# A change to a kernel

A Trainium2 kernel in raw Bass. Each change is traced through the code before it is run; then its result is given, and at the end why.

## The inputs

From the reference program:

~~~python
D_MODEL = 1024
BATCH = 1
SEQ = 1024
DEPTH = 1
N_MIXERS = 2
N_HYENA_LAYERS = (DEPTH + N_MIXERS - 1) // N_MIXERS
N_NA_LAYERS = DEPTH // N_MIXERS
GRID_W = 64
RMS_EPS = 1e-6
HY_SHORT_CONV = 3
HY_EMB_DIM = 33
HY_N_BANDS = (HY_EMB_DIM - 1) // 2
HY_FILTER_WIDTH = 64
HY_FAST_DECAY_PCT = 0.3
HY_SLOW_DECAY_PCT = 1.5
HY_DECAY_TARGET = 1e-2
NA_HEADS = 16
NA_HEAD_DIM = D_MODEL // NA_HEADS
NA_KH = 8
NA_KW = 16
FFN_HIDDEN = -(-8 * D_MODEL // (3 * 256)) * 256
CTX_LEN = 256
GLA_HEADS = 4
GLA_DK = 128
GLA_DV = 256
GLA_KW = GLA_HEADS * GLA_DK
GLA_VW = GLA_HEADS * GLA_DV
GATE_RANK = 16
GATE_NORM = 16.0
CHUNK = 64
ROPE_BASE = 10000.0
POOL_WINDOWS = (2, 4, 8, 16)
POOL_GROUPS = 4
POOL_W = D_MODEL
POOL_GW = POOL_W // POOL_GROUPS
EPS = 1e-6
IN_SPLITS = (GLA_KW, GLA_KW, GLA_VW, GLA_VW, GATE_RANK, GATE_RANK, POOL_W, POOL_W, D_MODEL, D_MODEL)
D_IN = 2 * GLA_KW + 2 * GLA_VW + 2 * GATE_RANK + 2 * POOL_W + 2 * D_MODEL
_drawn_inputs = setup_inputs
def setup_inputs(seed=0):
    out = dict(first_inputs(seed))
    for name, value in second_inputs(seed + 1).items():
        if name != "x":
            out[name + "_2"] = value
    return out
def setup_inputs(seed=0):
    import zlib
    import numpy as np
    out = dict(_drawn_inputs(seed))
    spreads = {}
    factors = {'norm_mix': 2.866,
     'norm_ffn': 10.955,
     'norm_final': 7.892,
     'hy_b_in': 3.208,
     'hy_conv_b': 3.071,
     'hy_f_b1': 8.0,
     'hy_f_b2': 8.0,
     'hy_f_b3': 8.0,
     'hy_f_freq': 8.0,
     'hy_decay': 3.054,
     'b_mod_2': 4.713,
     'hy_b_out': 8.0,
     'ctx_2': 3.375,
     'gla_norm_g_2': 5.334,
     'pool_scale_2': 5.01}
    for name, (base, spread) in spreads.items():
        noise = np.random.default_rng([zlib.crc32(name.encode()), seed]).standard_normal(out[name].shape)
        drawn = base * np.exp(spread * noise) if base else spread * noise
        out[name] = __import__('jax').numpy.asarray(drawn.astype(out[name].dtype))
    for name, factor in factors.items():
        out[name] = (out[name] * factor).astype(out[name].dtype)
    return out
~~~

## The kernel

This version passes the check below. Parts that the changes do not touch are left out, as marked.

~~~python
from contextlib import ExitStack
import numpy as np
import concourse.bass as bass
from concourse import mybir
F32 = mybir.dt.float32
F32R = mybir.dt.float32r
ACT = mybir.ActivationFunctionType
ALU = mybir.AluOpType
ds = bass.ds
P = 128
D = 1024
T = 1024
KT = D // P
TC = 256
F = 2816
FPARTS = (8, 8, 6)
EPS = 1e-6
HEADS, DK, DV = 4, 128, 256
# ... lines 19 to 24 left out
HALF = N1 // 2
GROUPS = 16
POOL_WINDOWS = (2, 4, 8, 16)
PAD = 8
# ... lines 29 to 77 left out
PHASES = [("mlp0", 1, 0), ("zin0", 1, 1), ("norm1", 1, 0), ("zin1", 1, 1), ("mlp1", 1, 0), ("zin2", 1, 1),
# ... lines 79 to 83 left out
for _p, _ups in enumerate(UPS):
    for _u, (_name, _trips) in enumerate(_ups):
        PHASES += [(_name, 4 * _trips, 4 * _trips)]
        if len(_ups) > 1:
            PHASES += [(("normc", "normcb")[_u], 1, 0)]
    PHASES += [(f"down{_p}", 8, 8)]
MOD_AT = {}
for _j in range(4):
    MOD_AT[0, _j // 2, _j % 2] = range(3 * _j, 3 * _j + 3)
# ... lines 93 to 100 stand in the diff
    J0[_name], N0[_name] = _j, _n_
    _j += _jobs
    _n_ += _pan
NSPLIT = _n_
NPANELS = NSPLIT + GROUPS
V_PANEL = N0["heads"] + 3
assert N0["wout"] % 2 == 0
# ... lines 108 to 114 stand in the diff
class Steps:
    def __init__(self, eng, sem):
        self.eng, self.sem, self.n, self.base = eng, sem, 0, 0
# ... lines 118 to 120 left out
    def wait(self, but=0):
        self.eng.wait_ge(self.sem, self.base + (self.n - but))
    def link(self, ins):
        self.do(ins)
        self.wait()
    def enter(self, i, per):
        self.base, self.start = i * per, self.n
    def leave(self, trips, per):
        assert self.n - self.start == per, (self.n - self.start, per)
        self.base, self.n = 0, self.start + trips * per
def program(nc, d, out):
    ctx = ExitStack()
    with ctx:
# ... lines 134 to 136 left out
        def sem(name):
            return ctx.enter_context(nc.semaphore(name))
# ... lines 139 to 144 left out
        RH = o_wl + 8192
        RA = RH + 65536
        RX = RA + 65536
        RT = RX + 32768
        assert o_small + 568 <= o_raw and RT + 18880 <= nc.sbuf_usable_end
        K = 1024
# ... lines 151 to 153 left out
        mod = at("mod", [P, 24, 2], o_small + 32)
        mgs = at("mgs", [P, 8, 2], o_small + 224)
        macc = at("macc", [P, 8, 2], o_small + 288)
        nv, nr, nq = (at(f"n{x}", [P, 16], o_small + 352 + 64 * k) for k, x in enumerate("vrq"))
        nc_ = at("nctx", [P, 3, 2], o_small + 544)
        cv, cr, cq = (nc_[:, k, :] for k in range(3))
        gfm = at("gfm", [P, 8], o_small)
        wraw = at("wraw", [P, 2, 8, P], o_raw)
        whi = at("whi", [P, 2, 8, P], o_wh, F32R)
        wlo = at("wlo", [P, 2, 8, P], o_wl, F32R)
        H = at("H", [P, 2, KT, T], RH, F32R)
        A = at("A", [P, 2, KT, T], RA, F32R)
        X = at("X", [P, KT, T], RX)
        TT = [at(f"T{i}", [P, T], RT + 4 * K * i) for i in range(4)]
# ... lines 168 to 185 left out
        S = at("S", [P, KT, T], RA)
# ... lines 187 to 204 left out
        HC = [at("HCH", [P, KT, TC], RA + 24 * K, F32R), at("HCL", [P, KT, TC], RA + 56 * K, F32R)]
        QT = at("QT", [P, T], RA)
# ... lines 207 to 211 left out
        ROT = [at("ROTQ", [P, T], RA + 32 * K), at("ROTK", [P, T], RA + 36 * K)]
# ... lines 213 to 217 left out
        LRT = at("LRT", [48, T + TC], RA + 51 * K)
# ... lines 219 to 237 left out
        XN = at("XN", [P, KT, T], RA)
        ps = [ctx.enter_context(nc.psum_tensor(f"ps{s}", [P, 2 * 512], F32)) for s in range(4)]
# ... lines 240 to 251 left out
        hi_made, split_made = sem("hi_made"), sem("split_made")
        panel_done, aux_done = sem("panel_done"), sem("aux_done")
        evac = [sem(f"evac{s}") for s in range(4)]
        act_chain, dve_chain = sem("act_chain"), sem("dve_chain")
        ended = {e: sem(f"ended_{e}") for e in ("pe", "act", "dve")}
        def slot(phase, u):
            return (J0[phase] + u) % 4
        def turn(phase, u, i=0, per=0):
            return (J0[phase] + u) // 4 + i * (per // 4)
# ... lines 261 to 277 left out
        def steady(eng):
            eng.sem_inc(waited, 1)
# ... lines 280 to 288 left out
        n1, n2 = NormSems("mix", tiles=False), NormSems("ffn", tiles=False)
        n3, ncx, n4 = NormSems("x2"), NormSems("ctx"), NormSems("fin2", split=False)
        nf1 = NormSems("fin", chain=False, split=False)
# ... lines 292 to 302 left out
        spec_gm, spec_g, spec_xm, spec_y, spec_inv, spec_ev = (
            sem(f"spec_{x}") for x in ("gm", "g", "xm", "y", "inv", "ev"))
# ... lines 305 to 314 left out
            return y_out[g % 3], 16 * (g // 3 + 1)
        def y_rows(g):
            b = 64 * (g % 2) + 32 * (g // 8) + g // 2 % 4
# ... lines 318 to 323 stand in the diff
        dif_made, exp_made, qk_made = sem("dif_made"), sem("exp_made"), sem("qk_made")
        key_hi_used = sin_made
        kdc_made, colexp = sem("kdc_made"), sem("colexp")
# ... lines 327 to 342 left out
        def vcol(name, j=0):
            return vec[:, ds(VEC[name] + j, 1)]
# ... lines 345 to 352 left out
        def aux_at(h, a):
            return h * HA + (A0["heads"] + a)
        def evac_at(h, u):
# ... lines 356 to 362 stand in the diff
            def begin(u):
                free("heads", u, h, HJ)
            n0 = N0["heads"]
            pe.wait_ge(wup_in, h * 16 + 16)
            for u in range(2):
                begin(u)
                for c in range(2):
                    last = mm(p(u)[:, c * 512:(c + 1) * 512], wup_h[32 * u:32 * u + 16, :],
                              LRT[32 * u:32 * u + 16, c * 512:(c + 1) * 512], start=True, stop=True)
                last.then_inc(aux_done, 1)
            begin(2)
            for u in range(2):
# ... lines 375 to 386 stand in the diff
                    for a, w in parts:
                        last = mm(p(5)[:, 0:TC], w[:, (n0 + 1) % 2, k, :], operand(HC, a, k, 0, TC),
                                  start=(k == 0 and a == 0 and w is whi), stop=(k == KT - 1 and w is wlo))
                last.then_inc(panel_done if parts[0][1] is wlo else key_hi_used, 1)
            def values(u, act, tiles, t0):
                begin(u)
                for pair in (((0, 2), (1, 3)) if tiles == 4 else ((0,), (1,))):
                    for parts in (((0, whi), (1, whi)), ((0, wlo),)):
                        if u == 8 and parts[0][1] is wlo:
                            pe.wait_ge(split_made, h * HP + (n0 + 4))
# ... lines 397 to 403 left out
            pe.wait_ge(hi_made, h * HP + (n0 + 4))
            values(8, H, 4, 0).then_inc(aux_done, 1)
            values(9, H, 4, 4).then_inc(aux_done, 1)
            values(10, HC, 2, 0).then_inc(panel_done, 2)
# ... lines 408 to 442 left out
            def projection(u, n):
                pe.wait_ge(split_made, h * HP + (n0 + n + 1))
                begin(u)
                panel_mm(p(u), (n0 + n) % 2, H, T, 8).then_inc(panel_done, 1)
# ... lines 447 to 461 left out
            for c in range(NCH):
                last = mm(p(26)[:, c:c + 1], chunk(TT[2], c), ones[:, 0:1], start=True, stop=True)
            last.then_inc(aux_done, 1)
            pe.wait_ge(split_made, h * HP + (n0 + HP))
            begin(27)
            panel_mm(p(27), (n0 + HP - 1) % 2, H, T, 8, part=range(KT // 2))
            pe.wait_ge(o_r, h + 1)
            for c in range(NCH):
# ... lines 470 to 489 stand in the diff
                A_(KDC[:, u, :], p(2)[:, u * 512:u * 512 + TC], ACT.Abs, bias=vcol(("b_gf", "b_gb")[u], h)
                   ).then_inc(gate_abs, 1)
            act.wait_ge(gate_abs, h * 4 + 4)
            ch.link(A_(KDC[:, :, :], KDC[:, :, :], ACT.Exp, scale=-1.0))
            A_(KDC[:, :, :], KDC[:, :, :], ACT.Ln, bias=1.0).then_inc(gate_ln, 1)
            act.wait_ge(panel_done, h * HP + (N0["heads"] + 1))
            copied(3, QT[:, :], p(3)[:, :], scale=DK ** -0.5)
            def swap(e, src):
                act.wait_ge(ga_out[e], h * 16 + 16)
                act.wait_ge(evac[slot("heads", 3 + e)], evac_at(h, 3 + e))
                for o in range(0, P, 64):
# ... lines 501 to 517 stand in the diff
            act.wait_ge(exp_made, h * 5 + 2)
            act.wait_ge(dif_made, h * 4 + 2)
            A_(TT[0][:, :], TT[3][:, :], ACT.Exp, scale=inv).then_inc(exp_made, 1)
            act.wait_ge(exp_made, h * 5 + 3)
            A_(TT[3][:, :], TT[3][:, :], ACT.Exp, scale=-inv).then_inc(exp_made, 1)
            act.wait_ge(dif_made, h * 4 + 3)
            A_(KDC[:, :, :], KDC[:, :, :], ACT.Exp, scale=-inv).then_inc(exp_made, 1)
            swap(1, KTt)
            act.wait_ge(dif_made, h * 4 + 4)
            for dr in range(2):
                mid, end = ((CH // 2 - 1, CH - 1), (CH // 2, 0))[dr]
                A_(col[dr][:, 10:18], BB[dr][:, mid::CH], ACT.Exp, scale=inv).then_inc(colexp, 1)
                A_(col[dr][:, 20:28], BB[dr][:, end::CH], ACT.Exp, scale=inv).then_inc(colexp, 1)
                A_(col[dr][:, 28:30], BBC[:, dr, end::CH], ACT.Exp, scale=inv).then_inc(colexp, 1)
                A_(col[dr][:, 30:40], dcol[dr][:, :], ACT.Exp, scale=inv).then_inc(colexp, 1)
            act.wait_ge(aux_done, aux_at(h, 5))
            act.wait_ge(x_spilled, 16)
            copied(8, V[:, 0:4, :].rearrange("p c v -> p (c v)"), p(8)[:, :])
            act.wait_ge(aux_done, aux_at(h, 6))
            copied(9, V[:, 4:8, :].rearrange("p c v -> p (c v)"), p(9)[:, :])
            act.wait_ge(panel_done, h * HP + (N0["heads"] + 4))
            copied(10, VC[:, :, :].rearrange("p c v -> p (c v)"), p(10)[:, 0:2 * DV])
            act.wait_ge(aux_done, aux_at(h, 7))
# ... lines 541 to 545 left out
            for u, dr, chunks in STATE_JOBS:
                act.wait_ge(aux_done, aux_at(h, u - 4))
                for c in chunks:
                    i_ = A_(SR[dr][:, c + (1, -1)[dr], :], p(u)[:, (c % 4) * DV:(c % 4 + 1) * DV], ACT.Copy,
                            scale=col[dr][:, 30 + c:31 + c])
                i_.then_inc(evac[slot("heads", u)], 1)
            for e in range(2):
                act.wait_ge(panel_done, h * HP + (N0["heads"] + 5 + e))
                A_(SZA[e][:, :], p(21 + e)[:, :], ACT.Silu).then_inc(evac[slot("heads", 21 + e)], 1)
            for e in range(2):
                act.wait_ge(aux_done, aux_at(h, 17 + e))
# ... lines 557 to 560 left out
            def gate_a(e):
                u = 25 + 2 * e
                act.wait_ge(panel_done, h * HP + (N0["heads"] + 7 + e))
                A_(SGA[e][:, :], p(u)[:, :], ACT.Sigmoid).then_inc(evac[slot("heads", u)], 1)
                act.wait_ge(evac[slot("heads", u)], evac_at(h, u))
                act.dma_start(gad[ds(h * 2 + e, 1), :, :].rearrange("k p t -> (k p) t"), SGA[e][:, :]
                              ).then_inc(ga_out[e], 16)
            gate_a(0)
            act.wait_ge(o_var, h + 1)
            ch.link(A_(nr[:, 0:8], nv[:, 0:8], ACT.Ln))
            A_(nr[:, 0:8], nr[:, 0:8], ACT.Exp, scale=-0.5).then_inc(o_r0, 1)
# ... lines 572 to 578 stand in the diff
            def ev(u):
                return evac[slot("heads", u)]
            def by_chunk(t):
                return t.rearrange("p (c j) -> p c j", j=CH)
# ... lines 583 to 590 stand in the diff
            for c in range(NCH):
                ch.do(V_.tensor_tensor_scan(chunk(BB[0], c), ones, chunk(TT[1], c), 0.0, ALU.mult, ALU.add))
            dve.wait_ge(gate_abs, h * 4 + 2)
            V_.tensor_scalar(TT[3][:, :], p(1)[:, :], vcol("b_gb", h), 0.0, ALU.add, ALU.min).then_inc(ev(1), 1)
            dve.wait_ge(ev(1), evac_at(h, 1))
            dve.wait_ge(gate_ln, h * 3 + 2)
# ... lines 597 to 602 left out
            dve.wait_ge(gate_abs, h * 4 + 4)
            for u in range(2):
                i_ = V_.tensor_scalar(BBC[:, u, :], p(2)[:, u * 512:u * 512 + TC], vcol(("b_gf", "b_gb")[u], h), 0.0,
                                      ALU.add, ALU.min)
                if u:
                    i_.then_inc(ev(2), 1)
            dve.wait_ge(ev(2), evac_at(h, 2))
            dve.wait_ge(gate_ln, h * 3 + 3)
# ... lines 611 to 728 left out
        def _(sp):
# ... lines 730 to 743 left out
            def panels(lo, hi):
                assert lo >= 2 and (hi - lo) % 2 == 0
                with sp.Fori(0, (hi - lo) // 2) as i:
                    for u in range(2):
                        n = lo + u + i * 2
                        sp.wait_ge(split_made, n - 1)
                        panel(n, (lo + u) % 2)
# ... lines 751 to 864 left out
            def mixed_panels(lo, hi):
                for n in range(lo, hi):
                    for f in loads.get(n, ()):
                        modp(f)
                    sp.wait_ge(split_made, n - 1)
# ... lines 870 to 873 left out
            sp.wait_ge(panel_done, N0["down0"] + 8)
            conditions()
            modp(12)
            modp(13)
            mixed_panels(N0["up1"] + 2, N0["down1"] + 2)
# ... lines 879 to 888 stand in the diff
            sp.wait_ge(panel_done, n)
            sp.dma_start(COS[:, :], d["cos"]).then_inc(rot_in, 16)
            n = N0["heads"] + 1
            xsv = xs.rearrange("(k p) t -> p k t", p=P)
            def head_stores(h):
                sp.wait_ge(aux_done, aux_at(h, 3))
                sp.dma_start(wup_h[:, :], d["wup"][:, ds(h * DK + DK, DK)]).then_inc(wup_in, 16)
                for e in range(2):
                    sp.wait_ge(on_made, h * 2 + (e + 1))
                    sp.dma_start(ond[ds(h * 2 + e, 1), :, :].rearrange("k p t -> (k p) t"), OE[e][:, :]
                                 ).then_inc(on_out[e], 16)
# ... lines 900 to 909 stand in the diff
                for u in range(HP):
                    sp.wait_ge(split_made, h * HP + (n + u - 1))
                    panel(h * HP + (n + u), (n + u) % 2)
                head_stores(h)
            n += HP * (HEADS - 1)
            panels(n, n + HP)
            n += HP
            sp.wait_ge(split_made, n - 1)
            panel(n, n % 2)
            sp.wait_ge(aux_done, aux_at(HEADS, 0))
# ... lines 920 to 925 left out
        def _(pool):
            for s in range(2):
                pool.wait_ge(raw_in[s], 16)
                nc.gpsimd.tensor_copy(whi[:, s, :, :], wraw[:, s, :, :]).then_inc(hi_made, 1)
                pool.wait_ge(hi_made, s + 1)
                nc.gpsimd.tensor_tensor(wlo[:, s, :, :], wraw[:, s, :, :], whi[:, s, :, :].bitcast(F32), ALU.subtract
                                        ).then_inc(split_made, 1)
# ... lines 933 to 970 left out
        def _(pe):
            mm = nc.tensor.matmul
            def free(phase, u, i=0, per=0):
                q = turn(phase, u, i, per)
                if not (isinstance(q, int) and q == 0):
                    pe.wait_ge(evac[slot(phase, u)], q)
            def panel_mm(p, ws, act, width, nk, ready=None, order=range(KT), part=range(KT)):
                last = None
                step = min(512, width)
                for q, k in enumerate(order[:nk]):
                    if q not in part:
                        continue
                    if ready is not None:
                        pe.wait_ge(ready[0], ready[1] + q + 1)
                    for w, a in ((whi, 0), (whi, 1), (wlo, 0)):
                        for c in range(width // step):
                            last = mm(p[:, c * step:(c + 1) * step], w[:, ws, k, :],
                                      operand(act, a, k, c * step, step),
start=(q == 0 and w is whi and a == 0), stop=(q == nk - 1 and w is wlo))
                return last
            def panel_jobs(phase, trips, act, nk=8, ready=None, per=4, order=range(KT)):
                n0 = N0[phase]
# ... lines 993 to 997 left out
            def norm_sums(phase, *accs, width=T):
                free(phase, 0)
                j = 0
                for acc, n, full in accs:
                    pe.wait_ge(n.acc, full)
                    for c in range(width // P):
                        last = mm(ps[slot(phase, 0)][:, j:j + 1], acc[:, c * P:(c + 1) * P], ones[:, 0:1],
                                  start=True, stop=True)
                        j += 1
                last.then_inc(aux_done, 1)
            def norm_spread(phase, n, r, width=T):
                pe.wait_ge(n.r, 1)
                for c in range(width // P):
                    last = mm(ps[slot(phase, 0)][:, c * P:(c + 1) * P], r[:, c:c + 1].to_broadcast([P, P]), ident,
                              start=True, stop=True)
                last.then_inc(n.rb, 1)
# ... lines 1014 to 1184 left out
            def output(u, part=range(KT)):
# ... lines 1186 to 1190 left out
                if part[-1] == KT - 1:
                    last.then_inc(panel_done, 1)
# ... lines 1193 to 1204 left out
            for p, nf in enumerate(FPARTS):
                for u, (up_, trips) in enumerate(UPS[p]):
                    panel_jobs(up_, trips, H)
                    if len(UPS[p]) > 1:
                        if u == 0:
                            norm_sums("normc", (cxacc, ncx, KT + 2), width=TC)
                        else:
                            free("normcb", 0)
# ... lines 1213 to 1232 stand in the diff
                for u in range(4):
                    n = N0["pool"] + 4 * g + u
                    pe.wait_ge(split_made, n + 1)
                    free("pool", 6 * g + u)
                    panel_mm(ps[slot("pool", 6 * g + u)], n % 2, H, T, 8).then_inc(panel_done, 1)
                pe.wait_ge(pool_in, 32 * (g + 1))
                for m in range(2):
                    free("pool", 6 * g + 4 + m)
                    for k in range(2):
                        pe.wait_ge(pd_made, 2 * g + k + 1)
                        for c in range(2):
                            last = mm(ps[slot("pool", 6 * g + 4 + m)][:, c * 512:(c + 1) * 512],
                                      wpl[:, k, m * P:(m + 1) * P], pd[k][:, c * 512:(c + 1) * 512],
                                      start=(k == 0), stop=(k == 1))
# ... lines 1247 to 1252 stand in the diff
        @block.scalar
        def _(act):
            A_ = nc.scalar.activation
# ... lines 1256 to 1259 left out
            def rsqrt(n, w=8, v=nv, r=nr):
                act.wait_ge(n.var, 1)
                ch.link(A_(r[:, 0:w], v[:, 0:w], ACT.Ln))
                A_(r[:, 0:w], r[:, 0:w], ACT.Exp, scale=-0.5).then_inc(n.r0, 1)
            def norm_hi(n, hi, shift, ring=TT):
                for k in range(KT):
                    act.wait_ge(n.h, k + 1)
                    A_(hi(k), ring[k % 2][:, :], ACT.Identity, bias=shift(k)).then_inc(n.hi, 1)
            def h_hi(k):
                return H[:, 0, k, :]
            def gained_hi(n, src, dst, gain):
                A_(dst, src, ACT.Copy, scale=gain).then_inc(n.hi, 1)
# ... lines 1272 to 1300 left out
            def decays(m):
# ... lines 1302 to 1304 left out
                for r in range(2):
                    i_ = A_(tap[m % 4][:, r * 512:(r + 1) * 512], dec[:, r * 512:(r + 1) * 512], ACT.Exp,
                            scale=tcol[:, r, 0, m:m + 1], bias=tcol[:, r, 1, m:m + 1])
# ... lines 1308 to 1448 left out
            with act.Fori(0, 2) as i:
                for u in range(4):
                    e = i * 4 + u
                    act.wait_ge(evac[slot("down2", u)], turn("down2", u, i, 4) + 1)
                    act.wait_ge(nf1.acc, e + 1)
                    steady(act)
                    x = X[:, ds(e, 1), :].rearrange("p a t -> p (a t)")
                    A_(TT[0][:, :], x, ACT.Square).then_inc(nf1.sq, 1)
# ... lines 1457 to 1474 stand in the diff
            for q, t in enumerate(O_ORDER):
                if q == 2:
                    act.wait_ge(on_made, 2 * HEADS)
# ... lines 1478 to 1484 left out
                A_(A[:, 0, t, :], src[:, :], ACT.Copy).then_inc(za_hi, 1)
# ... lines 1486 to 1489 left out
                if q == 3:
                    for u in range(2):
                        act.wait_ge(ga_out[u], 16 * (HEADS + 1))
# ... lines 1493 to 1540 left out
            xsv = xs.rearrange("(k p) t -> p k t", p=P)
# ... lines 1542 to 1550 left out
        def _(dve):
# ... lines 1552 to 1571 left out
            def norm_tiles(n, phase, src, gain, hi=None, lo=None, shift=None, ring=TT, width=T):
                r = ps[slot(phase, 0)][:, 0:width]
                def low(k):
                    dve.wait_ge(n.hi, k + 1)
                    V_.scalar_tensor_tensor(out=lo(k), in0=ring[k % 2][:, :], scalar=shift(k), in1=hi(k).bitcast(F32),
                                            op0=ALU.add, op1=ALU.subtract).then_inc(n.lo, 1)
                dve.wait_ge(n.rb, 1)
                for k in range(KT):
                    if k >= 2 and hi is not None:
                        dve.wait_ge(n.lo, k - 1)
                    V_.scalar_tensor_tensor(out=src(k) if hi is None else ring[k % 2][:, :], in0=src(k),
                                            scalar=gain(k), in1=r, op0=ALU.mult, op1=ALU.mult).then_inc(n.h, 1)
                    if k and hi is not None:
                        low(k - 1)
                dve.wait_ge(n.h, KT)
                dve.sem_inc(evac[slot(phase, 0)], 1)
                if hi is not None:
                    low(KT - 1)
            def h_hi(k):
                return H[:, 0, k, :]
            def h_lo(k):
                return H[:, 1, k, :]
            def x_tile(k):
# ... lines 1595 to 1787 left out
            for p, nf in enumerate(FPARTS):
# ... lines 1789 to 1794 left out
                    ch.link(V_.tensor_tensor(gfm[:, :], mgs[:, :, 0], vec[:, VEC["norm_final"]:VEC["norm_final"] + 8],
                                             ALU.mult))
# ... lines 1797 to 1799 left out
                for q, (ph, trips) in enumerate(UPS[p]):
# ... lines 1801 to 1816 left out
                    if last:
                        if q == 0:
                            norm_rstd(ncx, "normc", cv[:, :], cr[:, :], cq[:, :])
                            dve.sem_inc(evac[slot("normc", 0)], 1)
# ... lines 1821 to 1830 left out
                with dve.Fori(0, 2) as i:
                    for u in range(4):
                        e = i * 4 + u
                        dve.wait_ge(panel_done, e + (N0[ph] + 1))
                        x = X[:, ds(e, 1), :].rearrange("p a t -> p (a t)")
                        V_.tensor_tensor(x, ps[slot(ph, u)][:, :], x, ALU.add).then_inc(evac[slot(ph, u)], 1)
                        dve.wait_ge(evac[slot(ph, u)], turn(ph, u, i, 4) + 1)
# ... lines 1838 to 1859 stand in the diff
            for q, t in enumerate(O_ORDER):
                if t < 2:
                    dve.wait_ge(ga_out[t], 16 * (HEADS + 1))
                src = OE[t % 2] if t >= KT - 2 else TT[q % 4 if q < 4 else q - 6]
                dve.wait_ge(za_hi, q + 1)
                V_.tensor_tensor(A[:, 1, t, :], src[:, :], A[:, 0, t, :].bitcast(F32), ALU.subtract).then_inc(za_lo, 1)
            dve.wait_ge(ga_in, 64)
            with dve.Fori(0, 2) as i:
                for u in range(4):
                    e, s = i * 4 + u, slot("mixa", u)
                    x = X[:, ds(e, 1), :].rearrange("p a t -> p (a t)")
                    dve.wait_ge(panel_done, e + (N0["mixa"] + 1))
                    V_.tensor_tensor(x, x, ps[s][:, :], ALU.mult).then_inc(evac[s], 1)
                    dve.wait_ge(evac[s], turn("mixa", u, i, 4) + 1)
                    dve.sem_inc(ma_made, 1)
# ... lines 1875 to 1879 left out
            dve.sem_inc(pool_pad, 1)
            for g, w in enumerate(POOL_WINDOWS):
                dve.wait_ge(pool_in, 32 * (g + 1))
                for u in range(2):
# ... lines 1884 to 1891 left out
                    lo = PAD - w // 2
# ... lines 1893 to 1895 left out
                for m in range(2):
                    s = slot("pool", 6 * g + 4 + m)
                    dve.wait_ge(aux_done, A0["pool"] + 2 * g + m + 1)
# ... lines 1899 to 1902 left out
                    V_.tensor_tensor(A[:, 1, 2 * g + m, :], TT[2 + m][:, :], A[:, 0, 2 * g + m, :].bitcast(F32),
                                     ALU.subtract).then_inc(pb_lo, 1)
                    dve.wait_ge(pb_lo, 2 * g + m + 1)
            with dve.Fori(0, KT // 4) as i:
                for u in range(4):
                    e, s, t = i * 4 + u, slot("mixb", u), TT[u % 2]
                    dve.wait_ge(panel_done, e + (N0["mixb"] + 1))
                    V_.tensor_tensor(t[:, :], X[:, ds(e, 1), :].rearrange("p a t -> p (a t)"), ps[s][:, :], ALU.mult
                                     ).then_inc(evac[s], 1)
                    dve.wait_ge(evac[s], turn("mixb", u, i, 4) + 1)
# ... lines 1913 to 1915 left out
                    V_.tensor_tensor(H[:, 1, ds(e, 1), :].rearrange("p a t -> p (a t)"), t[:, :],
                                     H[:, 0, ds(e, 1), :].rearrange("p a t -> p (a t)").bitcast(F32), ALU.subtract
                                     ).then_inc(m_lo, 1)
# ... lines 1919 to 1924 stand in the diff
                    dve.wait_ge(panel_done, e + (N0["wout2"] + 1))
                    x = XN[:, ds(e, 1), :].rearrange("p a t -> p (a t)")
                    V_.scalar_tensor_tensor(out=x, in0=ps[s][:, :],
                                            scalar=mod[:, ds(e + 16, 1), 0:1].rearrange("p a b -> p (a b)"), in1=x,
# ... lines 1929 to 1931 left out
            norm_tiles(n4, "norm4", lambda k: XN[:, k, :], lambda k: vcol("final2", k))
def _constants():
# ... lines 1934 to 1942 left out
    n1, k1 = np.arange(N1, dtype=f8)[:, None], np.arange(HALF, dtype=f8)[None, :]
# ... lines 1944 to 1949 left out
    r, n2 = np.arange(P)[:, None], np.arange(N2)[None, :]
# ... lines 1951 to 1984 left out
    for g, wd in enumerate(POOL_WINDOWS):
        lo = np.clip(tt - wd // 2, 0, T - 1)
        hi = np.clip(tt + (wd - 1 - wd // 2), 0, T - 1)
# ... lines 1988 to 1991 left out
def _layout(x):
# ... lines 1993 to 2018 left out
    def add(w, f, rows=slice(None)):
        out.append(panel(w[rows, f * P:(f + 1) * P]))
    win, wi2 = g["hy_w_in"][0], g["w_in_2"][0]
    q_, k_, v_, za, lr, ub, zb, ga, gb = np.cumsum([0, 512, 512, 1024, 1024, 32, 1024, 1024, 1024])
# ... lines 2023 to 2041 left out
    for h in range(HEADS):
        add(wi2[:, q_:k_], h)
        add(wi2[:, k_:v_], h)
        first = (N0["heads"] + 2) % 2
# ... lines 2046 to 2080 left out
~~~

## The check

Each version is built for the chip and then run in the instruction-level simulator with its race detector on. The run must end, and the outputs must be finite and agree with the reference within bounds. A version can fail by a data race, a semaphore race, a deadlock, NaN or inf, wrong values, a read of memory that it has not written, or a refusal by the build. The simulator fills memory that was never written with NaN and refuses most reads of bytes that still belong to an earlier tile.

## Change 1, to the kernel above

~~~diff
--- before.py
+++ after.py
@@ -93,8 +93,8 @@
 for _j in range(6):
     MOD_AT[1, (_j + 1) // 2, (_j + 1) % 2] = range(12 + 2 * _j, 14 + 2 * _j)
 HJ, HP, HA = 28, 8, 19
-PHASES += [("normf", 1, 0), ("lr", 1, 0), ("norm3", 1, 0), ("lrx", 1, 1), ("heads", HJ * HEADS, HP * HEADS), ("mixa", 8, 8),
-           ("pool", 24, 16), ("gb", 8, 8), ("mixb", 8, 8), ("wout2", 8, 8), ("norm4", 1, 0)]
+PHASES += [("norm3s", 1, 0), ("lrx", 1, 0), ("norm3", 1, 0), ("lr", 1, 1), ("heads", HJ * HEADS, HP * HEADS), ("mixa", 8, 8),
+           ("pool", 24, 16), ("gb", 8, 8), ("mixb", 8, 8), ("normf", 1, 0), ("wout2", 8, 8), ("norm4", 1, 0)]
 J0, N0, A0 = {}, {}, {}
 _j = _n_ = 0
 for _name, _jobs, _pan in PHASES:
@@ -108,7 +108,7 @@
 assert V_PANEL % 2 == 0 and HP % 2 == 0
 _a = 0
 AUX = {"norm1": 1, "mlp0": 1, "mlp1": 1, "mlp2": 1, "ztap": 2 * N2, "sfwd": len(SFWD) - X0_SFWD, "inv": len(INV), "norm2": 1,
-       "normf": 1, "normc": 1, "lr": 1, "heads": HA * HEADS, "pool": 8, "norm4": 1}
+       "norm3s": 1, "normc": 1, "lrx": 1, "heads": HA * HEADS, "pool": 8, "norm4": 1}
 for _name, _, _ in PHASES:
     A0[_name] = _a
     _a += AUX.get(_name, 0)
@@ -318,6 +318,10 @@
             return slice(b, b + 29, 4)
         skip_made, y_made, y_hi, y_lo = sem("skip_made"), sem("y_made"), sem("y_hi"), sem("y_lo")
         xr_in = sem("xr_in")
+        gx_hi, gx_lo, gx0 = n2.hi, n2.lo, KT
+        r3_out, lrt_made, shift_made = n1.rb, n1.r0, n1.var
+        R3 = ROT[1]
+        shift_lr = cv[:, 0:1]
         sg_made, ff_prod, ff_hi, ff_lo = (sem(x) for x in ("sg_made", "ff_prod", "ff_hi", "ff_lo"))
         x_spilled, rot_in, cx_in = sem("x_spilled"), sem("rot_in"), sem("cx_in")
         gate_abs, gate_ln, wup_in = sem("gate_abs"), sem("gate_ln"), sem("wup_in")
@@ -356,7 +360,7 @@
             return h * (HJ // 4) + (turn("heads", u) + 1)
         O_ORDER = (0, 4, 2, 3, 7, 6, 1, 5)
         STATE_JOBS = ((17, 0, range(0, 4)), (18, 1, range(4, NCH)), (19, 0, range(4, NCH - 1)), (20, 1, range(1, 4)))
-        def heads_pe(pe, h, free, panel_mm):
+        def heads_pe(pe, h, free, panel_mm, first=False):
             mm = nc.tensor.matmul
             def p(u):
                 return ps[slot("heads", u)]
@@ -375,12 +379,21 @@
                 last = mm(p(2)[:, u * 512:u * 512 + TC], wup_h[32 * u:32 * u + 16, :],
                           LRT[32 * u:32 * u + 16, T:T + TC], start=True, stop=True)
             last.then_inc(aux_done, 1)
-            pe.wait_ge(split_made, h * HP + (n0 + 1))
-            begin(3)
-            panel_mm(p(3), n0 % 2, H, T, 8).then_inc(panel_done, 1)
-            pe.wait_ge(split_made, h * HP + (n0 + 2))
-            begin(4)
-            panel_mm(p(4), (n0 + 1) % 2, H, T, 8).then_inc(aux_done, 1)
+            lag = 3 if first else KT
+            for k in range(KT + lag):
+                if k < KT:
+                    if k == 0:
+                        pe.wait_ge(split_made, h * HP + (n0 + 1))
+                        begin(3)
+                    last = panel_mm(p(3), n0 % 2, H, T, 8, (n3.lo, 0) if first else None, part=range(k, k + 1))
+                    if k == KT - 1:
+                        last.then_inc(panel_done, 1)
+                if k >= lag:
+                    if k == lag:
+                        pe.wait_ge(split_made, h * HP + (n0 + 2))
+                        begin(4)
+                    last = panel_mm(p(4), (n0 + 1) % 2, H, T, 8, part=range(k - lag, k - lag + 1))
+            last.then_inc(aux_done, 1)
             begin(5)
             for parts in (((0, whi), (1, whi)), ((0, wlo),)):
                 for k in range(KT):
@@ -470,20 +483,27 @@
                 last = mm(chunk(p(26), c), nr[:, c:c + 1].to_broadcast([P, P]), ident, start=True, stop=True)
             last.then_inc(o_rb, 1)
             panel_mm(p(27), (n0 + HP - 1) % 2, H, T, 8, part=range(KT // 2, KT)).then_inc(panel_done, 1)
-        def heads_act(act, h, ch):
+        def gate_act(act, h, u, ch):
+            A_ = nc.scalar.activation
+            t = TT[2 * u]
+            act.wait_ge(aux_done, aux_at(h, u + 1))
+            steady(act)
+            A_(t[:, :], ps[slot("heads", u)][:, :], ACT.Abs, bias=vcol(("b_gf", "b_gb")[u], h)).then_inc(gate_abs, 1)
+            yield
+            act.wait_ge(gate_abs, h * 4 + u + 1)
+            ch.link(A_(t[:, :], t[:, :], ACT.Exp, scale=-1.0))
+            yield
+            A_(t[:, :], t[:, :], ACT.Ln, bias=1.0).then_inc(gate_ln, 1)
+        def heads_act(act, h, ch, first=False):
             A_ = nc.scalar.activation
             inv = 1.0 / GATE_NORM
             def p(u):
                 return ps[slot("heads", u)]
             def copied(u, out_, in_, **kw):
                 A_(out_, in_, ACT.Copy, **kw).then_inc(evac[slot("heads", u)], 1)
-            for u, t in ((0, TT[0]), (1, TT[2])):
-                act.wait_ge(aux_done, aux_at(h, u + 1))
-                steady(act)
-                A_(t[:, :], p(u)[:, :], ACT.Abs, bias=vcol(("b_gf", "b_gb")[u], h)).then_inc(gate_abs, 1)
-                act.wait_ge(gate_abs, h * 4 + u + 1)
-                ch.link(A_(t[:, :], t[:, :], ACT.Exp, scale=-1.0))
-                A_(t[:, :], t[:, :], ACT.Ln, bias=1.0).then_inc(gate_ln, 1)
+            for u in range(1 if first else 0, 2):
+                for _ in gate_act(act, h, u, ch):
+                    pass
             act.wait_ge(aux_done, aux_at(h, 3))
             steady(act)
             for u in range(2):
@@ -501,17 +521,20 @@
                     A_(ROT[e][o:o + 32, :], src[o + 32:o + 64, :], ACT.Copy)
                     i_ = A_(ROT[e][o + 32:o + 64, :], src[o:o + 32, :], ACT.Copy)
                 i_.then_inc(swapped, 1)
-            swap(0, QT)
+            if not first:
+                swap(0, QT)
             act.wait_ge(aux_done, aux_at(h, 4))
             act.wait_ge(on_out[1], h * 16 + 16)
             copied(4, KTt[:, :], p(4)[:, :])
             act.wait_ge(key_hi_used, h + 3)
-            act.wait_ge(split_made, h * HP + V_PANEL)
+            act.wait_ge(hi_made if first else split_made, h * HP + V_PANEL)
             act.wait_ge(raw_in[V_PANEL % 2], h * (HP // 2 * 16) + (V_PANEL // 2 + 1) * 16)
             steady(act)
             A_(whi[:, V_PANEL % 2, :, :], wraw[:, V_PANEL % 2, :, :], ACT.Copy).then_inc(hi_made, 1)
             act.wait_ge(panel_done, h * HP + (N0["heads"] + 2))
             copied(5, KC[:, :], p(5)[:, 0:TC])
+            if first:
+                swap(0, QT)
             act.wait_ge(dif_made, h * 4 + 1)
             A_(TT[1][:, :], TT[0][:, :], ACT.Exp, scale=inv).then_inc(exp_made, 1)
             A_(TT[2][:, :], TT[0][:, :], ACT.Exp, scale=-inv).then_inc(exp_made, 1)
@@ -572,7 +595,11 @@
             gate_a(1)
         HEAD_STEPS = 78
         HEAD_ACT_STEPS = 4
-        def heads_dve(dve, h, ch):
+        def gate_dve(dve, h):
+            dve.wait_ge(gate_abs, h * 4 + 1)
+            nc.vector.tensor_scalar(TT[1][:, :], ps[slot("heads", 0)][:, :], vcol("b_gf", h), 0.0, ALU.add, ALU.min
+                                    ).then_inc(evac[slot("heads", 0)], 1)
+        def heads_dve(dve, h, ch, first=False):
             V_ = nc.vector
             def p(u):
                 return ps[slot("heads", u)]
@@ -583,8 +610,8 @@
             def at_col(t, j):
                 v = by_chunk(t)
                 return v[:, :, j:j + 1].to_broadcast([P, v.shape[1], CH])
-            dve.wait_ge(gate_abs, h * 4 + 1)
-            V_.tensor_scalar(TT[1][:, :], p(0)[:, :], vcol("b_gf", h), 0.0, ALU.add, ALU.min).then_inc(ev(0), 1)
+            if not first:
+                gate_dve(dve, h)
             dve.wait_ge(ev(0), evac_at(h, 0))
             dve.wait_ge(gate_ln, h * 3 + 1)
             ch.link(V_.tensor_tensor(TT[1][:, :], TT[1][:, :], TT[0][:, :], ALU.subtract))
@@ -879,10 +906,10 @@
             panels(N0["down1"] + 2, N0["up2"] + 2)
             sp.wait_ge(panel_done, N0["up2"])
             sp.dma_start(CX[:, :, :], d["ctxT"].rearrange("(k p) t -> p k t", p=P)).then_inc(cx_in, 16)
-            panels(N0["up2"] + 2, N0["lrx"])
+            panels(N0["up2"] + 2, N0["lr"])
             sp.wait_ge(aux_done, A0["ztap"] + 2 * N2)
             sp.dma_start(wup_h[:, :], d["wup"][:, 0:DK]).then_inc(wup_in, 16)
-            n = N0["lrx"]
+            n = N0["lr"]
             for q in range(2):
                 sp.wait_ge(split_made, n + q - 1)
                 panel(n + q, (n + q) % 2)
@@ -900,10 +927,12 @@
             for u in range(HP):
                 sp.wait_ge(split_made, n + u - 1)
                 panel(n + u, (n + u) % 2)
+                if u == 1:
+                    sp.wait_ge(gx_lo, gx0 + KT)
+                    sp.dma_start(xsv, X[:, :, :]).then_inc(x_spilled, 16)
                 if u == 2:
-                    sp.wait_ge(nf1.h, KT)
-                    sp.dma_start(xsv, X[:, :, :]).then_inc(x_spilled, 16)
                     sp.wait_ge(x_spilled, 16)
+                    sp.wait_ge(n3.h, KT)
                     sp.dma_start(SIN[:, :], d["sin"]).then_inc(rot_in, 16)
             head_stores(0)
             with sp.Fori(1, HEADS - 1) as h:
@@ -1213,20 +1242,26 @@
                             norm_spread("normcb", ncx, cr, TC)
                 panel_jobs(f"down{p}", 2, A, nk=nf, ready=(ff_lo, f0))
                 f0 += nf
-            norm_sums("normf", (TT[2], nf1, KT + 1), (TT[3], n3, KT + 1))
-            pe.wait_ge(split_made, N0["lrx"] + 1)
+            pe.wait_ge(split_made, N0["lr"] + 1)
+            free("lrx", 0)
+            ws = N0["lr"] % 2
+            panel_mm(ps[slot("lrx", 0)], ws, H, T, 8, (gx_lo, gx0), part=range(KT - 3))
+            norm_sums("norm3s", (TT[3], n3, KT + 1), (TT[2], nf1, KT + 1))
+            panel_mm(ps[slot("lrx", 0)], ws, H, T, 8, (gx_lo, gx0), part=range(KT - 3, KT)).then_inc(aux_done, 1)
+            free("norm3", 0)
+            norm_spread("norm3", n3, nr[:, 0:8])
+            for k in range(KT):
+                for w in (whi, wlo):
+                    last = mm(ps[slot("norm3s", 0)][:, 16:17], w[:, ws, k, :].bitcast(F32), mod[:, k, 0:1],
+                              start=(k == 0 and w is whi), stop=(k == KT - 1 and w is wlo))
+            last.then_inc(shift_made, 1)
             free("lr", 0)
-            ws = N0["lrx"] % 2
             pe.wait_ge(ncx.lo, KT)
-            panel_mm(ps[slot("lr", 0)], ws, HC, TC, 8).then_inc(aux_done, 1)
-            free("norm3", 0)
-            norm_spread("norm3", n3, nr[:, 8:16])
-            norm_spread("normf", nf1, nr[:, 0:8])
-            free("lrx", 0)
-            panel_mm(ps[slot("lrx", 0)], ws, H, T, 8, (n3.lo, 0)).then_inc(panel_done, 1)
-            for q in ("lr", "lrx"):
-                pe.wait_ge(evac[slot(q, 0)], turn(q, 0) + 1)
-            with pe.Fori(0, HEADS) as h:
+            panel_mm(ps[slot("lr", 0)], ws, HC, TC, 8).then_inc(panel_done, 1)
+            pe.wait_ge(evac[slot("lr", 0)], turn("lr", 0) + 1)
+            pe.wait_ge(lrt_made, 2)
+            heads_pe(pe, 0, free, panel_mm, first=True)
+            with pe.Fori(1, HEADS) as h:
                 heads_pe(pe, h, free, panel_mm)
             panel_jobs("mixa", 2, A, ready=(za_lo, 0), order=O_ORDER)
             for g in range(4):
@@ -1247,6 +1282,8 @@
                     last.then_inc(aux_done, 1)
             panel_jobs("gb", 2, H)
             panel_jobs("mixb", 2, A, ready=(pb_lo, 0))
+            free("normf", 0)
+            norm_spread("normf", nf1, nr[:, 8:16])
             panel_jobs("wout2", 2, H, ready=(m_lo, 0))
             norm_sums("norm4", (TT[2], n4, KT + 2))
             norm_spread("norm4", n4, nr)
@@ -1457,18 +1494,35 @@
                     act.wait_ge(n3.acc, e + 1)
                     steady(act)
                     A_(TT[1][:, :], x, ACT.Square, scale=vcol("norm_final", e)).then_inc(n3.sq, 1)
+                    A_(H[:, 0, ds(e, 1), :].rearrange("p a t -> p (a t)"), x, ACT.Copy, scale=gfm[:, ds(e, 1)]
+                       ).then_inc(gx_hi, 1)
             rsqrt(n3, 16)
-            act.wait_ge(nf1.rb, 1)
-            A_(TT[3][:, :], ps[slot("normf", 0)][:, :], ACT.Copy).then_inc(evac[slot("normf", 0)], 1)
-            norm_hi(n3, h_hi, lambda k: mod[:, k, 0:1])
-            act.wait_ge(aux_done, A0["lr"] + 1)
-            A_(LRT[0:48, T:T + TC], ps[slot("lr", 0)][0:48, 0:TC], ACT.Copy).then_inc(evac[slot("lr", 0)], 1)
-            act.wait_ge(panel_done, N0["lrx"] + 1)
-            A_(LRT[0:48, 0:T], ps[slot("lrx", 0)][0:48, :], ACT.Copy).then_inc(evac[slot("lrx", 0)], 1)
             for u in range(2):
                 act.sem_inc(on_out[u], 16)
                 act.sem_inc(ga_out[u], 16)
-            with act.Fori(0, HEADS) as h:
+            act.wait_ge(n3.rb, 1)
+            A_(R3[:, :], ps[slot("norm3", 0)][:, :], ACT.Copy).then_inc(r3_out, 1)
+            def hx_hi(k):
+                act.wait_ge(n3.h, k + 1)
+                A_(H[:, 0, k, :], TT[2 + k % 2][:, :], ACT.Identity, bias=mod[:, k, 0:1]).then_inc(n3.hi, 1)
+            hx_hi(0)
+            act.wait_ge(evac[slot("norm3s", 0)], turn("norm3s", 0) + 1)
+            act.wait_ge(evac[slot("lrx", 0)], turn("lrx", 0) + 1)
+            A_(LRT[0:48, 0:T], LRT[0:48, 0:T], ACT.Identity, bias=shift_lr[0:48, :]).then_inc(lrt_made, 1)
+            hx_hi(1)
+            hx_hi(2)
+            act.wait_ge(panel_done, N0["lr"] + 1)
+            A_(LRT[0:48, T:T + TC], ps[slot("lr", 0)][0:48, 0:TC], ACT.Copy).then_inc(evac[slot("lr", 0)], 1)
+            hx_hi(3)
+            ch.enter(0, HEAD_ACT_STEPS)
+            gate = gate_act(act, 0, 0, ch)
+            for k in range(4, KT):
+                next(gate, None)
+                hx_hi(k)
+            act.wait_ge(n3.lo, KT - 1)
+            heads_act(act, 0, ch, first=True)
+            ch.leave(0, HEAD_ACT_STEPS)
+            with act.Fori(1, HEADS) as h:
                 ch.enter(h, HEAD_ACT_STEPS)
                 heads_act(act, h, ch)
                 ch.leave(HEADS, HEAD_ACT_STEPS)
@@ -1838,22 +1892,51 @@
                         if last:
                             add_square(nf1, e, TT[2][:, :], TT[0][:, :], 1)
                             add_square(n3, e, TT[3][:, :], TT[1][:, :], 1)
-            sl = slot("normf", 0)
-            dve.wait_ge(aux_done, A0["normf"] + 1)
-            ch.link(V_.tensor_scalar(nv[:, 0:8], ps[sl][:, 0:8], 1.0 / D, EPS, ALU.mult, ALU.add))
-            ch.link(V_.tensor_scalar(nv[:, 8:16], ps[sl][:, 8:16], 1.0 / D, None, ALU.mult))
-            V_.scalar_tensor_tensor(out=nv[:, 8:16], in0=nv[:, 0:8], scalar=EPS, in1=nv[:, 8:16],
+                            dve.wait_ge(gx_hi, e + (gx0 + 1))
+                            V_.scalar_tensor_tensor(out=H[:, 1, ds(e, 1), :].rearrange("p a t -> p (a t)"), in0=x,
+                                                    scalar=gfm[:, ds(e, 1)],
+                                                    in1=H[:, 0, ds(e, 1), :].rearrange("p a t -> p (a t)").bitcast(F32),
+                                                    op0=ALU.mult, op1=ALU.subtract).then_inc(gx_lo, 1)
+            sl = slot("norm3s", 0)
+            dve.wait_ge(aux_done, A0["norm3s"] + 1)
+            ch.link(V_.tensor_scalar(nv[:, 8:16], ps[sl][:, 8:16], 1.0 / D, EPS, ALU.mult, ALU.add))
+            ch.link(V_.tensor_scalar(nv[:, 0:8], ps[sl][:, 0:8], 1.0 / D, None, ALU.mult))
+            V_.scalar_tensor_tensor(out=nv[:, 0:8], in0=nv[:, 8:16], scalar=EPS, in1=nv[:, 0:8],
                                     op0=ALU.mult, op1=ALU.add).then_inc(n3.var, 1)
             newton(n3, nv[:, :], nr[:, :], nq[:, :])
             dve.wait_ge(n3.r, 1)
             dve.sem_inc(nf1.r, 1)
-            norm_tiles(n3, "norm3", x_tile, lambda k: gfm[:, k:k + 1], h_hi, h_lo, lambda k: mod[:, k, 0:1])
-            dve.wait_ge(evac[slot("normf", 0)], turn("normf", 0) + 1)
-            for k in range(KT):
-                V_.scalar_tensor_tensor(out=X[:, k, :], in0=X[:, k, :], scalar=vcol("norm_final", k), in1=TT[3][:, :],
-                                        op0=ALU.mult, op1=ALU.mult).then_inc(nf1.h, 1)
-            dve.wait_ge(nf1.h, KT)
-            with dve.Fori(0, HEADS) as h:
+            r3 = ps[slot("norm3", 0)]
+            def hx(k):
+                if k >= 2:
+                    dve.wait_ge(n3.lo, k - 1)
+                V_.scalar_tensor_tensor(out=TT[2 + k % 2][:, :], in0=X[:, k, :], scalar=gfm[:, k:k + 1],
+                                        in1=(r3 if k < 2 else R3)[:, :], op0=ALU.mult, op1=ALU.mult).then_inc(n3.h, 1)
+            def hx_lo(k):
+                dve.wait_ge(n3.hi, k + 1)
+                V_.scalar_tensor_tensor(out=H[:, 1, k, :], in0=TT[2 + k % 2][:, :], scalar=mod[:, k, 0:1],
+                                        in1=H[:, 0, k, :].bitcast(F32), op0=ALU.add, op1=ALU.subtract).then_inc(n3.lo, 1)
+            dve.wait_ge(n3.rb, 1)
+            hx(0)
+            dve.wait_ge(r3_out, 2)
+            V_.tensor_tensor(LRT[0:48, 0:T], ps[slot("lrx", 0)][0:48, :], R3[0:48, :], ALU.mult
+                             ).then_inc(evac[slot("lrx", 0)], 1)
+            hx(1)
+            hx_lo(0)
+            dve.wait_ge(shift_made, 2)
+            V_.tensor_copy(shift_lr, ps[sl][:, 16:17]).then_inc(evac[sl], 1)
+            dve.wait_ge(n3.h, 2)
+            dve.sem_inc(evac[slot("norm3", 0)], 1)
+            for k in range(2, KT):
+                hx(k)
+                hx_lo(k - 1)
+                if k == 4:
+                    gate_dve(dve, 0)
+            hx_lo(KT - 1)
+            ch.enter(0, HEAD_STEPS)
+            heads_dve(dve, 0, ch, first=True)
+            ch.leave(0, HEAD_STEPS)
+            with dve.Fori(1, HEADS) as h:
                 ch.enter(h, HEAD_STEPS)
                 heads_dve(dve, h, ch)
                 ch.leave(HEADS, HEAD_STEPS)
@@ -1919,6 +2002,12 @@
                     dve.wait_ge(m_lo, e + 1)
             sum_start(n4, TT[2][:, :])
             dve.wait_ge(xr2_in, 16 * KT)
+            dve.wait_ge(nf1.rb, 1)
+            for k in range(KT):
+                V_.scalar_tensor_tensor(out=XN[:, k, :], in0=XN[:, k, :], scalar=vcol("norm_final", k),
+                                        in1=ps[slot("normf", 0)][:, :], op0=ALU.mult, op1=ALU.mult).then_inc(nf1.h, 1)
+            dve.wait_ge(nf1.h, KT)
+            dve.sem_inc(evac[slot("normf", 0)], 1)
             with dve.Fori(0, 2) as i:
                 for u in range(4):
                     e, s = i * 4 + u, slot("wout2", u)
~~~

### Trace

1. The diff in order.
- PHASES/AUX: four one-job phases become norm3s, lrx, norm3, lr. The panel moves to lr, and normf moves before wout2.
- New names: gx_hi/gx_lo on n2.hi/lo, r3_out/lrt_made/shift_made on n1.rb/r0/var, R3 on ROT[1], shift_lr on cv.
- heads_pe: jobs 3 and 4 run in k slices, with lag 3 in the first head.
- gate_act/gate_dve are split out; swap(0) moves and a hi_made wait replaces split_made for the first head.
- SP: panel indices renamed, spill at u==1 on gx_lo, SIN behind n3.h.
- PE: lrx runs on unnormalised H, then sums, spread, shift product, lr. Head 0 is peeled and normf comes late.
- ACT/DVE: H receives x*gfm in down2, hx/hx_hi/hx_lo are woven with the gate of head 0, and XN is scaled at the end.

2. Slots. Let heads start at slot s. The four preceding jobs take s, s+1, s+2, s+3 (norm3s, lrx, norm3, lr), since four jobs are one full turn. Head jobs 0 to 3 reuse them in that order. Evacuations: norm3s by `V_.tensor_copy(shift_lr, ...)`, lrx by the LRT multiply, norm3 by `dve.sem_inc`, lr by the ACT copy. Each is one increment. Later, mixa, pool, gb and mixb total 48 jobs, so normf sits at s, wout2 at s+1..s+4, norm4 at s+1. wout2 u=3 needs normf's evacuation, which DVE gives after `nf1.h, KT` and before its wout2 loop. PE's earlier wout2 jobs do not need it. Counts agree.

3. aux_done and panel_done. PE issues norm_sums (A0["norm3s"]+1), then the lrx tail (+2), matching AUX. lr raises panel_done to N0["lr"]+1 = N0["heads"]. The panel buffer is read by lrx, the shift product and lr, all at or before that increment, so panel n0+1 cannot overwrite it early.

4. Reused semaphores. n1.rb, n1.r0 and n1.var stand at 1 after norm1; the new waits are for 2. PE's shift increment follows its n3.r wait, long after norm1. gx waits are 8+e+1, assuming n2.hi/lo ended at KT; the NormSems body is left out, though gained_hi shows `.hi` on a norm without tiles. No wait can be met by the other increment.

5. H early write. ACT writes H[:,0,e] in down2 after `evac[slot("down2", u)]`, which follows panel_done of job e. Every up2 matmul precedes that on PE, and down2 reads A. DVE writes H[:,1,e] after gx_hi 8+e+1. gfm is computed before down2's DVE loop with ch.link, and the evac increment comes later. HC is at RA+24K and RA+56K, outside both H and R3 (RA+36K..40K). LRT (51K..56K) is written after n3.rb, when down2 is finished.

6. Arithmetic. The reference quantity is W^T(gfm*x*r + shift). The new one is r*(W^T gx) + W^T shift. R3 holds r on every partition, and r varies only by token, so it factors out. The shift product sums whi and wlo in fp32. The sums are swapped: columns 0:8 are n3, 8:16 nf1. `in0=nv[:, 8:16], scalar=EPS, in1=nv[:, 0:8]` is the old expression with halves exchanged, and norm3 spreads nr[:, 0:8]. normf spreads nr[:, 8:16], while head code visible writes only nr[:, 0:8].

7. Shift column 16 in norm3s' bank: does `start` disturb unread sums? PE writes it after n3.r, reached only after DVE read columns 0:16. The Trainium skill's PSUM page says the flag clears bits, not data. DVE copies column 16 after shift_made 2. shift_lr reuses cv, whose norm was finished earlier. Operands are legal: one PSUM input each, partition start 0.

8. Waits for head 0, by hand. DVE hx(0) raises n3.h 1. ACT copies R3 (r3_out 2), then hx_hi(0). DVE does LRT, hx(1), hx_lo(0), the shift copy, the norm3 release. ACT adds the bias (lrt_made 2), does hx_hi(1) and hx_hi(2) (n3.h 3 needs n3.lo 1, present). PE's lr waits for ncx.lo and its slot's evacuation, not for n3.lo; ACT copies it and PE starts head jobs 0, 1, 2. ACT at k=4 waits aux for job 0, which needs no n3.lo. DVE at k=4 finishes hx(4), hx_lo(3), then waits gate_abs 1, set before hx_hi(4). k=5 does Exp, k=6 Ln, k=7 finds the generator ended. PE's job 3 takes n3.lo 1..8; job 4 begins at k=3 with the job 0 evacuation from gate_dve. No cycle.

9. TT ring. hx uses TT[2], TT[3]; gate 0 uses TT[0], TT[1]. Gate 1 writes TT[2] only after n3.lo 7, which is hx_lo(6), the last TT[2] reader. n3.lo 7 also follows hx(7), so DVE's hx no longer reads X or R3 when ACT proceeds.

10. Chain counts. ACT: gate 0, gate 1, KDC Exp, Ln of nr = 4 = HEAD_ACT_STEPS. `leave(0, 4)` restores n to start, `enter(h, 4)` adds 4h, so h=1 starts at start+4. DVE's gate was never a chained step; 78 stays.

11. hi_made for panel V. ACT overwrites whi slot V%2, holding panel V-2. Its split was awaited by PE (`n0 + 2` = V-1) before key_hi_used, and hi_made V means panel V-1's hi exists. Panel V-1's subtraction uses the other slot. raw_in covers wraw.

12. Moved swap. ROT[0] is written after copied(5); it stays before ACT's dif_made wait. Jobs 4 and 5 need evacuations of jobs 0 and 1, which DVE gives from gate results. DVE's rotation lines are left out, but the printed part of DVE reaches ev(1) first. swap(1) writes R3's bytes after dif_made, past hx.

13. Spill. gx_lo 16 means X is final; xs now holds raw x. SIN waits both the spill and n3.h 8. XN is scaled by norm_final times the normf spread before the residual add, after xr2_in. Values are unchanged.

14. PSUM reads of norm3. ACT's `A_(R3, ps[slot("norm3", 0)])` and DVE's hx(0) both start at n3.rb 1, reading the same two banks. The skill's PSUM page says read against read by two engines also collides on the chip. Nothing orders these two. Both only read, so there is no ordinary data race; whether the check's detector flags two readers is not shown by the printed lines. This is the open risk; hx(1) is after r3_out.

15. Weighing: slots, counts, dataflow and lifetimes close. The riskiest new access is the shared PSUM read in step 14, ordered by no line and harmless in values unless read pairs are checked. The riskiest reuse is TT[2], closed by `act.wait_ge(n3.lo, KT - 1)`. The forecast is a pass, with a bank conflict as the main alternative.

Verdict before the run: it passes the check (chance of passing: 72 in 100).

### Result

The version failed with a data race.

~~~text
PsumBankConflict: PSUM bank conflict (core 0): Activation READ(ps2) and the earlier DVE READ(ps2) both use PSUM bank 4, partitions 0-31, and nothing orders them: the earlier instruction is DVE instruction #574 and engine Activation is only synchronized with DVE instructions through #573.
Prior Instruction I-12383 : DVE TensorScalarPtr wait:S[rb_x2]>=1 out=[dt.float32@T2_68_set:[[1024, 128], [1, 1024]]] in=[dt.float32@X_65_set:[[8192, 128], [1, 1024]], dt.float32@gfm_59_set:[[8, 128], [1, 1]], dt.float32@ps2_set:[[1024, 128], [1, 1024]]] op0=AluOpType.mult reverse0=False op1=AluOpType.mult reverse1=False apply_transpose=False is_tensor_scalar_addr=False is_scalar_tensor_tensor=True is_tensor_tensor_scan=False negate_second_output=False  update:S[h_x2]++1
Current Instruction I-9999 : ACT Activation wait:S[rb_x2]>=1 out=[dt.float32@ROTK_138_set:[[1024, 128], [1, 1024]]] in=[dt.float32@ps2_set:[[1024, 128], [1, 1024]], 0, 1, 0] func=ActivationFunctionType.Copy  update:S[rb_mix]++1
~~~

## Trying a fix

Step 14 already found this fault: ACT's `A_(R3[:, :], ...)` (I-9999, output ROTK) and DVE's `hx(0)` (I-12383, instruction #574) both read ps2, bank 4, on `rb_x2` 1, while Activation is synchronized with DVE only through #573. The repair must order the copy after `hx(0)`; `n3.h` 1 supplies that.

~~~diff
--- before.py
+++ after.py
@@ -1502,4 +1502,5 @@
                 act.sem_inc(ga_out[u], 16)
             act.wait_ge(n3.rb, 1)
+            act.wait_ge(n3.h, 1)
             A_(R3[:, :], ps[slot("norm3", 0)][:, :], ACT.Copy).then_inc(r3_out, 1)
             def hx_hi(k):
~~~

`hx(0)` raises `n3.h` to 1 on completion and needs nothing from the R3 copy, so the new wait cannot close a cycle. `hx(1)` already follows `r3_out` 2, which orders the remaining read of ps2 and also puts the next `n3.h` increment after the wait. No count changes. The remaining risk lies behind this stop: the peeled first head, the moved `swap`, and the late `normf` scaling had not yet been cleared. Chance of passing: 80 in 100.

The patched version passed the check.

The run confirms that ordering the ACT copy after `hx(0)` clears the reported conflict and that nothing behind it fails the check; the patched version was not run on a chip. The patch cures the fault. It gives up only the overlap of those two reads, which was the fault itself; the change stays whole. The "must" of the try is too strong: moving `dve.wait_ge(r3_out, 2)` above `hx(0)` would order the two reads the other way round. That version was not run.

## Why change 1 failed

The rule that decides the case is on the Trainium skill's PSUM page: two engines may not access one bank and quadrant at the same time, reads against reads included. The page measured exactly ScalarE read with VectorE read as `PSUM_COLLISION` on 20 of 20 executes with overlapping streams, mostly with wrong data. On the chip, an overlap of the two reads can raise that error and give wrong data.

Before the change, ACT copied only the "normf" slot and DVE's `norm_tiles` read the "norm3" slot, so each of these two spreads had one reading engine.

The trace in hindsight. Step 14 found the exact pair and stated that nothing orders it, then left it open because "whether the check's detector flags two readers is not shown by the printed lines". The result shows that the check reports such a pair and counts it as a data race. Step 15 then called the read "harmless in values unless read pairs are checked". That is false by the page cited in step 14, where colliding reads mostly return wrong data. The absence of an "ordinary data race" was allowed to outweigh the rule.

The printed code offered a contrast. In the gate code ACT and DVE do share a bank, but DVE waits for `gate_abs` first.

The count recounts in steps 2, 9 and 10 hold: 48 jobs between heads and normf, `n3.lo` 7 after `hx(7)` is issued, and four ACT chain steps.

To carry over. When a change lets two engines access one PSUM bank and quadrant, even if both only read, look for a chain of waits that orders the two accesses; two unordered readers on different engines are a conflict, not a harmless pair.
